# Reordering of the memory K/V projection, key-transpose copies and decode-state work across the DMA, ScalarE, VectorE and TensorE streams

A Trainium2 kernel in raw Bass, reviewed for correctness before it was run.

## The reference

~~~python
import math
import jax, jax.numpy as jnp
from jax import lax
import numpy as np
D_MODEL = 1024
BATCH = 1
SEQ = 1024
DEPTH = 1
DEC_BATCH = 8
DEC_SEQ = 4
PAST_LEN = 8192
PAGE_SIZE = 128
D_MIX = D_MODEL
D_POOL = D_MIX // 4
POOL_WINDOWS = (2, 4, 8, 16)
N_POOL_GROUPS = len(POOL_WINDOWS)
POOL_GW = D_POOL // N_POOL_GROUPS
POOL_BUF = max(POOL_WINDOWS) - 1
D_SSM = D_MIX - D_POOL
SSM_HEADDIM = 64
SSM_HEADS = D_SSM // SSM_HEADDIM
SSM_GROUPS = 2
SSM_HPG = SSM_HEADS // SSM_GROUPS
SSM_STATE = 128
CONV_W = 4
CONV_DIM = D_SSM + 2 * SSM_GROUPS * SSM_STATE
CHUNK = 128
D_IN = D_POOL + D_SSM + CONV_DIM + SSM_HEADS
N_MEM = 256
MEM_HEADS = 4
MEM_HD = D_MODEL // MEM_HEADS
D_FF = 2816
EPS = 1e-6
kernel_name = 'hybrid_pool_ssd_macaron_decode_step'
def rmsnorm(x, g):
    xf = x.astype(jnp.float32)
    y = xf * lax.rsqrt(jnp.mean(xf * xf, axis=-1, keepdims=True) + EPS)
    return (y * g.astype(jnp.float32)).astype(x.dtype)
def swiglu(h, w_gate, w_up, w_down):
    return (jax.nn.silu(h @ w_gate) * (h @ w_up)) @ w_down
def pool_mix(u, buf, start_pos, w_pool, pool_scale):
    b, t, _ = u.shape
    ext = jnp.concatenate([buf, u], axis=1)
    cs = jnp.cumsum(ext.astype(jnp.float32), axis=1)
    cs = jnp.concatenate([jnp.zeros_like(cs[:, :1]), cs], axis=1)
    pos = start_pos + jnp.arange(t)
    means = []
    for g, w in enumerate(POOL_WINDOWS):
        sl = slice(g * POOL_GW, (g + 1) * POOL_GW)
        hi = cs[:, POOL_BUF + 1:POOL_BUF + 1 + t, sl]
        lo = cs[:, POOL_BUF + 1 - w:POOL_BUF + 1 - w + t, sl]
        cnt = jnp.minimum(pos + 1, w).astype(jnp.float32)
        means.append((hi - lo) / cnt[None, :, None])
    mean = jnp.concatenate(means, axis=-1).astype(u.dtype)
    p = (mean - u).reshape(b, t, N_POOL_GROUPS, POOL_GW)
    out = jnp.einsum('btgc,gcd->btgd', p, w_pool).reshape(b, t, D_POOL) * pool_scale
    return out, ext[:, -POOL_BUF:]
def causal_conv(xbc, conv_buf, conv_w, conv_b):
    t = xbc.shape[1]
    ext = jnp.concatenate([conv_buf, xbc], axis=1)
    out = sum(ext[:, k:k + t] * conv_w[k] for k in range(CONV_W)) + conv_b
    return jax.nn.silu(out), ext[:, -(CONV_W - 1):]
def ssd_chunked(x, dt, a, bm, cm, h0, chunk):
    b, t = x.shape[:2]
    nc = t // chunk
    r = lambda z: z.reshape((b, nc, chunk) + z.shape[2:])
    xc, dtc, bc, cc = r(x), r(dt), r(bm), r(cm)
    acs = jnp.cumsum(dtc * a, axis=2)
    seg = acs[:, :, :, None] - acs[:, :, None, :]
    causal = (jnp.arange(chunk)[:, None] >= jnp.arange(chunk)[None, :])[None, None, :, :, None, None]
    decay = jnp.exp(jnp.where(causal, seg, -jnp.inf))
    scores = jnp.einsum('bclgn,bcsgn->bclsg', cc, bc)
    wgt = scores[..., None] * decay * dtc[:, :, None]
    y_diag = jnp.einsum('bclsgk,bcsgkp->bclgkp', wgt, xc)
    decay_end = jnp.exp(acs[:, :, -1:] - acs) * dtc
    states = jnp.einsum('bclgn,bclgk,bclgkp->bcgkpn', bc, decay_end, xc)
    chunk_decay = jnp.exp(acs[:, :, -1])
    def step(h, inp):
        st, dec = inp
        return h * dec[..., None, None] + st, h
    h_last, h_prev = lax.scan(step, h0, (jnp.moveaxis(states, 1, 0), jnp.moveaxis(chunk_decay, 1, 0)))
    h_prev = jnp.moveaxis(h_prev, 0, 1)
    y_off = jnp.einsum('bclgn,bcgkpn,bclgk->bclgkp', cc, h_prev, jnp.exp(acs))
    y = (y_diag + y_off).reshape(b, t, SSM_GROUPS, SSM_HPG, SSM_HEADDIM)
    return y, h_last
def token_mix(h, pool_buf, conv_buf, ssm_h0, start_pos, w_in, conv_w, conv_b, dt_bias, a_log,
              d_skip, ssm_norm, w_pool, pool_scale, w_out):
    b, t, _ = h.shape
    proj = h @ w_in
    u, z, xbc, dt_raw = jnp.split(proj, [D_POOL, D_POOL + D_SSM, D_POOL + D_SSM + CONV_DIM], axis=-1)
    pool_out, new_pool = pool_mix(u, pool_buf, start_pos, w_pool, pool_scale)
    xbc, new_conv = causal_conv(xbc, conv_buf, conv_w, conv_b)
    xs, bm, cm = jnp.split(xbc, [D_SSM, D_SSM + SSM_GROUPS * SSM_STATE], axis=-1)
    xs = xs.reshape(b, t, SSM_GROUPS, SSM_HPG, SSM_HEADDIM)
    bm = bm.reshape(b, t, SSM_GROUPS, SSM_STATE)
    cm = cm.reshape(b, t, SSM_GROUPS, SSM_STATE)
    dt = jax.nn.softplus(dt_raw.astype(jnp.float32) + dt_bias.astype(jnp.float32))
    dt = dt.reshape(b, t, SSM_GROUPS, SSM_HPG)
    a = -jnp.exp(a_log.astype(jnp.float32)).reshape(SSM_GROUPS, SSM_HPG)
    h0 = ssm_h0.astype(jnp.float32).reshape(b, SSM_GROUPS, SSM_HPG, SSM_HEADDIM, SSM_STATE)
    chunk = CHUNK if t % CHUNK == 0 else t
    y, h_last = ssd_chunked(xs, dt, a, bm, cm, h0, chunk)
    y = y + xs * d_skip.reshape(SSM_GROUPS, SSM_HPG, 1)
    y = y.reshape(b, t, D_SSM).astype(h.dtype)
    y = rmsnorm(y * jax.nn.silu(z), ssm_norm)
    out = jnp.concatenate([pool_out, y], axis=-1) @ w_out
    new_ssm = h_last.reshape(b, SSM_HEADS, SSM_HEADDIM, SSM_STATE)
    return out, new_pool, new_conv, new_ssm
def mem_kv(mem, g_mem, w_mem_k, w_mem_v):
    b = mem.shape[0]
    m = rmsnorm(mem, g_mem)
    k = (m @ w_mem_k).reshape(b, N_MEM, MEM_HEADS, MEM_HD)
    v = (m @ w_mem_v).reshape(b, N_MEM, MEM_HEADS, MEM_HD)
    return k, v
def cross_attn(h, k, v, w_xq, w_xo):
    b, t, _ = h.shape
    q = (h @ w_xq).reshape(b, t, MEM_HEADS, MEM_HD)
    s = jnp.einsum('bthd,bmhd->bhtm', q, k).astype(jnp.float32) * (MEM_HD ** -0.5)
    p = jax.nn.softmax(s, axis=-1).astype(v.dtype)
    o = jnp.einsum('bhtm,bmhd->bthd', p, v).reshape(b, t, D_MODEL)
    return o @ w_xo
def layer(x, k_mem, v_mem, pool_buf, conv_buf, ssm_h0, start_pos, lw):
    (g_ffn1, w1_gate, w1_up, w1_down, g_mix, w_in, conv_w, conv_b, dt_bias, a_log, d_skip,
     ssm_norm, w_pool, pool_scale, w_out, g_xq, w_xq, w_xo, g_ffn2, w2_gate, w2_up, w2_down) = lw
    x = x + 0.5 * swiglu(rmsnorm(x, g_ffn1), w1_gate, w1_up, w1_down)
    mix, new_pool, new_conv, new_ssm = token_mix(rmsnorm(x, g_mix), pool_buf, conv_buf, ssm_h0, start_pos,
                                                 w_in, conv_w, conv_b, dt_bias, a_log, d_skip, ssm_norm,
                                                 w_pool, pool_scale, w_out)
    x = x + mix
    x = x + cross_attn(rmsnorm(x, g_xq), k_mem, v_mem, w_xq, w_xo)
    x = x + 0.5 * swiglu(rmsnorm(x, g_ffn2), w2_gate, w2_up, w2_down)
    return x, new_pool, new_conv, new_ssm
def setup_inputs(seed: int = 0) -> dict:
    key = jax.random.key(seed)
    keys = iter(jax.random.split(key, 48))
    f32 = jnp.float32
    L = DEPTH
    def nrm(shape, scale):
        return jax.random.normal(next(keys), shape, f32) * scale
    def gain(shape):
        return 1.0 + 0.05 * jax.random.normal(next(keys), shape, f32)
    d = {}
    d['x_prompt'] = nrm((BATCH, SEQ, D_MODEL), 1.0)
    d['x_sample'] = nrm((DEC_BATCH, DEC_SEQ, D_MODEL), 1.0)
    d['mem_prompt'] = nrm((BATCH, N_MEM, D_MODEL), 1.0)
    d['cache_mem_k'] = nrm((L, DEC_BATCH, N_MEM, MEM_HEADS, MEM_HD), 1.0)
    d['cache_mem_v'] = nrm((L, DEC_BATCH, N_MEM, MEM_HEADS, MEM_HD), 1.0)
    d['state_pool'] = nrm((L, DEC_BATCH, POOL_BUF, D_POOL), 1.0)
    d['state_conv'] = nrm((L, DEC_BATCH, CONV_W - 1, CONV_DIM), 1.0)
    d['state_ssm'] = nrm((L, DEC_BATCH, SSM_HEADS, SSM_HEADDIM, SSM_STATE), 0.5)
    d['g_ffn1'] = gain((L, D_MODEL))
    d['w1_gate'] = nrm((L, D_MODEL, D_FF), D_MODEL ** -0.5)
    d['w1_up'] = nrm((L, D_MODEL, D_FF), D_MODEL ** -0.5)
    d['w1_down'] = nrm((L, D_FF, D_MODEL), D_FF ** -0.5)
    d['g_mix'] = gain((L, D_MODEL))
    d['w_in'] = nrm((L, D_MODEL, D_IN), D_MODEL ** -0.5)
    d['conv_w'] = nrm((L, CONV_W, CONV_DIM), CONV_W ** -0.5)
    d['conv_b'] = nrm((L, CONV_DIM), 0.02)
    dt0 = jnp.exp(jax.random.uniform(next(keys), (L, SSM_HEADS), f32, math.log(1e-3), math.log(1e-1)))
    d['dt_bias'] = dt0 + jnp.log(-jnp.expm1(-dt0))
    d['a_log'] = jnp.log(jax.random.uniform(next(keys), (L, SSM_HEADS), f32, 1.0, 16.0))
    d['d_skip'] = gain((L, SSM_HEADS))
    d['ssm_norm'] = gain((L, D_SSM))
    d['w_pool'] = nrm((L, N_POOL_GROUPS, POOL_GW, POOL_GW), POOL_GW ** -0.5)
    d['pool_scale'] = 0.5 + 0.1 * jax.random.normal(next(keys), (L, D_POOL), f32)
    d['w_out'] = nrm((L, D_MIX, D_MODEL), D_MIX ** -0.5)
    d['g_mem'] = gain((L, D_MODEL))
    d['w_mem_k'] = nrm((L, D_MODEL, D_MODEL), D_MODEL ** -0.5)
    d['w_mem_v'] = nrm((L, D_MODEL, D_MODEL), D_MODEL ** -0.5)
    d['g_xq'] = gain((L, D_MODEL))
    d['w_xq'] = nrm((L, D_MODEL, D_MODEL), D_MODEL ** -0.5)
    d['w_xo'] = nrm((L, D_MODEL, D_MODEL), D_MODEL ** -0.5)
    d['g_ffn2'] = gain((L, D_MODEL))
    d['w2_gate'] = nrm((L, D_MODEL, D_FF), D_MODEL ** -0.5)
    d['w2_up'] = nrm((L, D_MODEL, D_FF), D_MODEL ** -0.5)
    d['w2_down'] = nrm((L, D_FF, D_MODEL), D_FF ** -0.5)
    d['g_final'] = gain((D_MODEL,))
    return d
def reference(x_prompt, x_sample, mem_prompt, cache_mem_k, cache_mem_v, state_pool, state_conv, state_ssm,
              g_ffn1, w1_gate, w1_up, w1_down, g_mix, w_in, conv_w, conv_b, dt_bias, a_log, d_skip,
              ssm_norm, w_pool, pool_scale, w_out, g_mem, w_mem_k, w_mem_v, g_xq, w_xq, w_xo,
              g_ffn2, w2_gate, w2_up, w2_down, g_final):
    bp = x_prompt.shape[0]
    hp, hs = x_prompt, x_sample
    mk_p, mv_p, pool_p, conv_p, ssm_p = [], [], [], [], []
    pool_s, conv_s, ssm_s = [], [], []
    for l in range(DEPTH):
        lw = (g_ffn1[l], w1_gate[l], w1_up[l], w1_down[l], g_mix[l], w_in[l], conv_w[l], conv_b[l],
              dt_bias[l], a_log[l], d_skip[l], ssm_norm[l], w_pool[l], pool_scale[l], w_out[l],
              g_xq[l], w_xq[l], w_xo[l], g_ffn2[l], w2_gate[l], w2_up[l], w2_down[l])
        k_p, v_p = mem_kv(mem_prompt, g_mem[l], w_mem_k[l], w_mem_v[l])
        zero_pool = jnp.zeros((bp, POOL_BUF, D_POOL), x_prompt.dtype)
        zero_conv = jnp.zeros((bp, CONV_W - 1, CONV_DIM), x_prompt.dtype)
        zero_ssm = jnp.zeros((bp, SSM_HEADS, SSM_HEADDIM, SSM_STATE), jnp.float32)
        hp, pb, cb, sb = layer(hp, k_p, v_p, zero_pool, zero_conv, zero_ssm, 0, lw)
        mk_p.append(k_p)
        mv_p.append(v_p)
        pool_p.append(pb)
        conv_p.append(cb)
        ssm_p.append(sb)
        hs, pb2, cb2, sb2 = layer(hs, cache_mem_k[l], cache_mem_v[l], state_pool[l], state_conv[l],
                                  state_ssm[l], PAST_LEN, lw)
        pool_s.append(pb2)
        conv_s.append(cb2)
        ssm_s.append(sb2)
    y_prompt = rmsnorm(hp, g_final)
    y_sample = rmsnorm(hs, g_final)
    return (y_prompt, y_sample, jnp.stack(mk_p), jnp.stack(mv_p), jnp.stack(pool_p), jnp.stack(conv_p),
            jnp.stack(ssm_p), jnp.stack(pool_s), jnp.stack(conv_s), jnp.stack(ssm_s))
_drawn_inputs = setup_inputs
def setup_inputs(seed=0):
    import zlib
    import numpy as np
    out = dict(_drawn_inputs(seed))
    spreads = {}
    factors = {'d_skip': 3.27, 'g_xq': 8.0, 'g_ffn2': 3.847}
    for name, (base, spread) in spreads.items():
        noise = np.random.default_rng([zlib.crc32(name.encode()), seed]).standard_normal(out[name].shape)
        drawn = base * np.exp(spread * noise) if base else spread * noise
        out[name] = __import__('jax').numpy.asarray(drawn.astype(out[name].dtype))
    for name, factor in factors.items():
        out[name] = (out[name] * factor).astype(out[name].dtype)
    return out
~~~

## The kernel before

This version passed the check below.

Parts that the change does not touch are left out, as marked.

~~~python
from contextlib import ExitStack
import concourse.bass as bass
from concourse import mybir
F32 = mybir.dt.float32
F32R = mybir.dt.float32r
I32 = mybir.dt.int32
ALU = mybir.AluOpType
ACT = mybir.ActivationFunctionType
AX = mybir.AxisListType
P = 128
D = 1024
KT = D // P
SEQ = 1024
NB = 8
SL = 4
NS = NB * SL
T = SEQ + NS
TN = T // 3
NT = 3
LASTP = SEQ - 2 * TN
DFF = 2816
FT = DFF // P
CHUNKS = FT // 2
EPS = 1e-6
D_POOL, D_SSM, CONV_DIM, HEADS, HD, ST = 256, 768, 1280, 12, 64, 128
HG = HEADS // 2
CH = SEQ // P
Y_MID = (1, 3, 5)
YT = D_SSM // P
WINDOWS = (2, 4, 8, 16)
PBUF = 15
NMEM, MH, MHD = 256, 4, 256
ATT_SCALE = MHD ** -0.5
NHT = SEQ // P * MH
N_END, DG_END = 9, 45
S_MAX, S_SOFT, S_SCALE, S_BACK, S_VALUES, S_OUT, S_TURN = 17, 18, 19, 21, 22, 30, 31
G1, GMIX, GMEM, GXQ, GF2, GFIN, CW, CB, GSSM, PSC = 0, 8, 16, 24, 32, 40, 48, 88, 98, 104
NPAR = 106
U_F1, U_IN, U_MEM, U_KV, U_OUT, U_XQ, U_XO, U_F2 = 0, 66, 84, 86, 102, 110, 118, 126
U_END = U_F2 + 3 * FT
IN_BLOCKS = list(range(8, 18)) + [0, 1] + list(range(2, 8))
DT_TILES = ((0, 3 * P), (3 * P, 3 * P), (6 * P, T - 6 * P))
NORM_SUBS = ((0, 128), (128, 128), (256, 96))
TURNS = ((0, 0), (1, 0), (0, 1), (1, 1), (0, 2), (1, 2))
# ... lines 45 to 51 left out
def build(nc, A, O):
    ctx = ExitStack()
    with ctx:
# ... lines 55 to 61 left out
        KTB = KT * T * 4
# ... lines 63 to 109 left out
        NPRE = 3 + SEQ + NB * 7
# ... lines 111 to 117 left out
        NUE = PBUF + SEQ + NB * (PBUF + SL)
# ... lines 119 to 176 left out
        NTT = SEQ // P + 1
# ... lines 178 to 208 left out
        bank = [ctx.enter_context(nc.psum_tensor(f"bank{i}", [P, 512], F32)) for i in range(8)]
        x_spill = nc.dram_tensor("x_spill", [P, KT, T], F32).ap()
        kT_spill = nc.dram_tensor("kT_spill", [P, KT, NMEM], F32).ap()
        acs_row = nc.dram_tensor("acs_row", [CH * HEADS, P], F32).ap()
        eacs_row = nc.dram_tensor("eacs_row", [CH * HEADS, P], F32).ap()
        def sem(name):
            return ctx.enter_context(nc.semaphore(name))
# ... lines 216 to 306 left out
        def slot_of(w):
            return 2 + (w - U_KV) % 4 if U_KV <= w < U_OUT else w % 6
        def stat_index(v, n):
            return 3 * (1, 3, 4).index(v) + n
# ... lines 311 to 315 left out
        def wait_slot(eng, w, i):
            if isinstance(i, int):
                w, i = w + 6 * i, 0
                if U_KV <= w < U_OUT:
                    j = w - U_KV
                    if j < 4:
                        eng.wait_ge(p_ready, (48, 54)[j // 2])
# ... lines 323 to 349 left out
        def _(eng):
# ... lines 351 to 432 left out
                                      tails[SL * b:SL * b + SL, s, P:2 * P]).then_inc(tail_d[s], 16)
            unit(U_IN + 6, wv["w_in"][:, :, IN_BLOCKS[6] * P:(IN_BLOCKS[6] + 1) * P])
            for k in range(7, 18):
                unit(U_IN + k, wv["w_in"][:, :, IN_BLOCKS[k] * P:(IN_BLOCKS[k] + 1) * P])
                if k % 2 and k < 17:
                    tail_out(k - 7)
                    tail_out(k - 6)
            mp = A["mem_prompt"].rearrange("a (t p) d -> p (a t) d", p=P)
            for t in range(2):
                unit(U_MEM + t, mp[:, t:t + 1, :])
            tail_out(10)
            tail_out(11)
            def kv_unit(j):
                half, k = j // 4 % 2, j % 4 * 2
                unit(U_KV + j, wv[("w_mem_k", "w_mem_v")[j // 8]][:, k:k + 2, 512 * half:512 * half + 512])
            def kv_out(hv):
                eng.wait_ge(kv_ev, 2 * hv + 2)
                out = O[("mem_k_prompt", "mem_v_prompt")[hv // 2]].rearrange("l a (t p) h d -> p (l a t) (h d)", p=P)
                eng.dma_start(out[:, :, 512 * (hv % 2):512 * (hv % 2) + 512], kst[:, :, :]).then_inc(s_kvout, 16)
            def kt_out(h):
                for p_ in range(2):
                    eng.wait_ge(kt_copied, 2 * h + p_ + 1)
                    eng.dma_start(kT_spill[:, 4 * h + 2 * p_:4 * h + 2 * p_ + 2, :], kts[p_][:, :, :]).then_inc(s_ktout, 16)
            def dec_load(q_):
                eng.dma_start(dec[(q_ - 1) % 3][:, :, :].rearrange("p h l -> p (h l)"),
                              acs_row.rearrange("r l -> (r l)")[HEADS * P * (q_ - 1):HEADS * P * q_].partition_broadcast(P))\
                   .then_inc(s_x[(q_ - 1) % 3], 16)
            def cea_load(q_):
                eng.dma_start(cea[q_ % 2][:, :, :].rearrange("p h l -> p (h l)"),
                              eacs_row.rearrange("r l -> (r l)")[P * HEADS * (q_ - 1):P * HEADS * q_].partition_broadcast(P))\
                   .then_inc(s_x[3], 16)
            def h0_load(b):
                if b >= 4:
                    eng.wait_ge(s_h0[b % 4], 16)
                eng.dma_start(h0[:, b, :, :], h0_in[:, YT * b:YT * b + YT, :]).then_inc(s_h0[b % 4], 16)
            for j in range(4):
                kv_unit(j)
            eng.wait_ge(p_ready, 54)
            for j in range(4, 12):
                kv_unit(j)
                h0_load(j - 4)
                if j == 8:
                    eng.wait_ge(acs_c, 1)
                    eng.dma_start(acs_row[:, :], acsT[:, :]).then_inc(s_x[4], 16)
                    eng.dma_start(eacs_row[:, :], eacsT[:, :]).then_inc(s_x[4], 16)
                if j == 7:
                    kv_out(0)
                    kt_out(0)
            kv_unit(12)
            kv_out(1)
            kt_out(1)
            for j in (13, 14, 15):
                kv_unit(j)
            kv_out(2)
            for k in range(2):
                unit(U_OUT + k, wv["w_out"][:, :, k * P:(k + 1) * P])
            eng.wait_ge(s_h0n, YT)
            eng.dma_start(h0_out[:, 0:4 * YT, :], h0[:, 0:4, :, :].rearrange("p b j n -> p (b j) n")).then_inc(s_h0[0], 16)
            eng.wait_ge(s_x[4], 48)
            eng.wait_ge(yo_ready, NB)
            eng.wait_ge(s_ktout, 64)
            dec_load(1)
            dec_load(2)
            kv_out(3)
            for j in range(YT):
                eng.wait_ge(s_h0n, YT + j + 1)
                eng.dma_start(h0_out.rearrange("p (b j) n -> p b j n", j=YT)[:, 4:8, j, :], h0[:, 4:8, j, :])\
                   .then_inc(s_h0o, 16)
                if j == 1:
                    eng.wait_ge(s_h0[0], 48)
                    dec_load(3)
            cea_load(2)
            for k in (2, 3):
                unit(U_OUT + k, wv["w_out"][:, :, k * P:(k + 1) * P])
            for q_ in range(2, CH):
                eng.wait_ge(yd_ready, q_)
                eng.wait_ge(c_ready, 2 * (q_ - 1))
                cea_load(q_ + 1)
                if q_ + 2 <= CH:
                    dec_load(q_ + 2)
                if q_ == 6:
                    for k in (4, 5):
                        unit(U_OUT + k, wv["w_out"][:, :, k * P:(k + 1) * P])
            for n in range(2):
                eng.wait_ge(c_sum, (4, 7)[n])
                eng.dma_start(x[:, 0:YT, cols(n)], x_spill[:, 0:YT, cols(n)]).then_inc(s_back[n], 16)
            eng.wait_ge(s_hoc, 1)
            eng.dma_start(O["ssm_prompt"].rearrange("l a (j e) d n -> (e d) (l a j) n", e=2), hout[:, :, :])\
               .then_inc(s_hout, 16)
            eng.wait_ge(c_sum, CH + 1)
            eng.dma_start(x[:, 0:YT, cols(2)], x_spill[:, 0:YT, cols(2)]).then_inc(s_back[2], 16)
# ... lines 524 to 688 left out
        def _(eng):
            c = [0]
            def hi_unit(u0, j, i):
                w = u0 + j
                if isinstance(i, int) and w + 6 * i >= U_END:
# ... lines 694 to 697 left out
            def hi_pair(w):
                hi_unit(w, 0, 0)
                hi_unit(w, 1, 0)
            def link(ins):
                c[0] += 1
# ... lines 703 to 710 left out
            def x_evac(t):
                M = P if t < 8 else NS
# ... lines 713 to 715 left out
            def r_square(t):
                M = P if t < 8 else NS
# ... lines 718 to 729 left out
            def ffn(u0, f, i):
                for t in range(6):
                    ffn_turn(f, i, t)
                    if t == 0:
                        hi_unit(u0, 4, i)
                        hi_unit(u0, 5, i)
                    if t >= 4:
                        hi_unit(u0, 2 * t - 2, i)
                        hi_unit(u0, 2 * t - 1, i)
            def ffn_last_split(u0, f, v, base_, g):
                i = CHUNKS - 1
# ... lines 741 to 745 left out
                for t in range(4):
                    ffn_turn(f, i, t)
                    if t == 0:
                        hi_unit(u0, 4, i)
                        hi_unit(u0, 5, i)
                split(0)
                ffn_turn(f, i, 4)
                hi_unit(u0, 6, i)
                hi_unit(u0, 7, i)
                ffn_turn(f, i, 5)
                hi_unit(u0, 8, i)
                hi_unit(u0, 9, i)
                split(1)
                split(2)
            def ffn_last_rows(u0, f, base_):
                i = CHUNKS - 1
                for t in range(4):
                    ffn_turn(f, i, t)
                    if t == 0:
                        hi_unit(u0, 4, i)
                        hi_unit(u0, 5, i)
                for n in range(2):
                    eng.wait_ge(f_x, base_ - 24 + 8 * (n + 1))
# ... lines 769 to 787 left out
            eng.wait_ge(tr_act, 3)
            hi_unit(U_F1, 0, 0)
            for k in range(4):
                norm_hi(0, k, x, G1)
            hi_unit(U_F1, 1, 0)
            eng.wait_ge(tr_dve, 3)
            for k in range(4, KT):
                norm_hi(0, k, x, G1)
            x_evac(3)
            r_square(0)
            hi_unit(U_F1, 2, 0)
            r_square(1)
            hi_unit(U_F1, 3, 0)
            r_square(2)
            x_evac(4)
# ... lines 803 to 811 left out
            r_square(5)
            hi_unit(U_F1, 4, 0)
            hi_unit(U_F1, 5, 0)
            x_evac(7)
            ffn_turn(0, 0, 1)
# ... lines 817 to 829 left out
            for t in (4, 5):
                ffn_turn(0, 0, t)
                hi_unit(U_F1, 2 * t - 2, 0)
                hi_unit(U_F1, 2 * t - 1, 0)
            with eng.Fori(1, CHUNKS - 1) as i:
                ffn(U_F1, 0, i)
# ... lines 836 to 857 left out
            for pair in range(9):
# ... lines 859 to 875 left out
                for n in range(NT):
# ... lines 877 to 880 left out
                    if (pair, n) == (8, 1):
                        hi_pair(U_KV)
                    if pair >= 6:
                        for mm in range(2):
# ... lines 885 to 893 left out
            def kv_evict(hv):
                eng.wait_ge(kv_used, 4 * hv + 4)
                eng.wait_ge(m_rs, 1)
                if hv in (1, 2):
                    eng.wait_ge(kt_ready, 2 * hv)
                wait(eng, s_kvout, 16 * hv)
                for t in range(2):
                    eng.activation(kst[:, t, :], bank[6 + t][:, :], ACT.Copy, scale=nrm[:, 1, t:t + 1]).then_inc(kv_ev, 1)
            hi_unit(U_KV, 2, 0)
            eng.wait_ge(s_dexp, 1)
            link(eng.activation(ser[2][:, :, :], ser[1][:, :, :], ACT.Exp, scale=-1.0))
            eng.sem_inc(s_dexp, 1)
            link(eng.activation(expa[:, :, :], alog[:, :, :], ACT.Exp))
            eng.sem_inc(s_dexp, 1)
            hi_unit(U_KV, 3, 0)
            hi_unit(U_KV, 4, 0)
            kv_evict(0)
            eng.wait_ge(s_dec, 1)
            np_ = 8 * HEADS
            B7 = bank[3]
            fl = lambda t: t[:, :, :].rearrange("p c h -> p (c h)")
            link(eng.activation(acsT[:, :], bank[4][0:np_, 0:P], ACT.Copy))
            link(eng.activation(eacsT[:, :], acsT[:, :], ACT.Exp))
            eng.sem_inc(acs_c, 1)
            link(eng.activation(fl(dedt)[:, 0:np_], B7[:, np_:2 * np_], ACT.Exp))
            link(eng.activation(fl(cd)[:, 0:np_], B7[:, 2 * np_:3 * np_], ACT.Exp))
            link(eng.activation(fl(dedt)[0:NS, np_:np_ + HEADS], B7[0:NS, 3 * np_:3 * np_ + HEADS], ACT.Exp))
            link(eng.activation(ea_s[:, :, :].rearrange("p j t -> p (j t)"), bank[5][:, 0:YT * (NS + NB)], ACT.Exp))
            eng.sem_inc(s_dece, 1)
            for j in range(2):
                eng.wait_ge(t1, j + 1)
                eng.activation(xb[:, 512 * j:512 * j + 512], bank[j][0:NS, :], ACT.Copy).then_inc(t1_ev, 1)
            hi_unit(U_KV, 5, 0)
            eng.wait_ge(s_dec, 2)
            eng.activation(acs[:, :, :].rearrange("p c h -> p (c h)"), bank[4][:, P:P + np_], ACT.Copy)\
               .then_inc(acs_c, 1)
            eng.wait_ge(seg_ready, 1)
            eng.activation(ew[:, 0:HEADS * NS], bank[3][0:NS, 0:HEADS * NS], ACT.Exp).then_inc(e_done, 1)
            for j in (6, 7, 8):
                hi_unit(U_KV, j, 0)
            for b in range(NB):
                eng.wait_ge(s_h0t, 2 * b + 1)
                wait(eng, yo_ready, b - 1)
                eng.activation(h0T[:, b % 2, 0:512], bank[(0, 3)[b % 2]][:, :], ACT.Copy).then_inc(s_h0a, 1)
                if b == 0:
                    kv_evict(1)
                if b == 3:
                    kv_evict(2)
                if b < 7:
                    hi_unit(U_KV, 9 + b, 0)
            eng.wait_ge(yo_ready, NB)
            eng.activation(yb[:, :], bank[2][:, 0:3 * HD], ACT.Copy).then_inc(yc_done, 1)
            kv_evict(3)
            hi_pair(U_OUT)
            def decays(q_):
                d_ = dec[(q_ - 1) % 3]
                eng.wait_ge(s_x[(q_ - 1) % 3], 32 + 16 * ((q_ - 1) // 3 + 1))
                for g in range(2):
                    for h in range(HG * g, HG * g + HG):
                        ins = eng.activation(d_[:, h, :], d_[:, h, :], ACT.Relu, bias=acs[:, q_ - 1, h:h + 1], scale=-1.0)
                    link(ins)
                    eng.activation(d_[:, HG * g:HG * g + HG, :], d_[:, HG * g:HG * g + HG, :], ACT.Exp, scale=-1.0).then_inc(e_done, 1)
            def take_b(q_):
                eng.wait_ge(xd_ready, 2 + q_)
                wait(eng, st_ready, q_ - 2)
                if q_ == 2:
                    eng.wait_ge(s_h0st, 2 * YT)
                eng.activation(btok[q_ % 2][:, :, :].rearrange("p g n -> p (g n)"), bank[1][:, 256:512], ACT.Copy).then_inc(t1_ev, 1)
            def y_square(q_):
                M, tok = chunk(q_)[1:]
                eng.wait_ge(y_ev, q_ + 1)
                if q_ == 0:
                    eng.wait_ge(g_done, 1)
                eng.activation(z[:, :, tok], xs[:, :, tok], ACT.Square).then_inc(r_sq, 1)
            eng.wait_ge(s_h0x, 2)
            eng.wait_ge(xd_ready, 2)
            for j in range(YT):
                for e in range(2):
                    half = slice(64 * e, 64 * e + 64)
                    ins = eng.activation(dsk[half, j, :], ident[half, half], ACT.Copy, scale=dskip[half, j:j + 1])
            link(ins)
            take_b(1)
            eng.wait_ge(acs_c, 2)
            decays(1)
            for q_ in range(1, CH + 1):
                if q_ < CH:
                    decays(q_ + 1)
                    take_b(q_ + 1)
                y_square(q_ - 1)
                if q_ in (2, 4):
                    hi_unit(U_OUT, q_ // 2 + 1, 0)
            def pool_hi(n):
                eng.activation(h_hi[:, 0:2, cols(n)], pool_out[:, :, cols(n)], ACT.Copy).then_inc(po_hi, 1)
            eng.wait_ge(st_ready, CH)
            pool_hi(0)
# ... lines 989 to 1061 left out
            def y_out(t):
                M = P if t < 8 else NS
# ... lines 1064 to 1069 left out
        def _(eng):
# ... lines 1071 to 1083 left out
            def norm_sum(v, n):
# ... lines 1085 to 1087 left out
                eng.tensor_tensor(sq[:, 0, :], sq[:, 0, :], sq[:, 1, :], ALU.add).then_inc(n_sum, 1)
            def w_split(u, i=0):
                w = u + 6 * i
                if isinstance(w, int) and w >= U_END:
# ... lines 1092 to 1095 left out
            def w_pair(w):
                w_split(w)
                w_split(w + 1)
            def norm_rs(v, n):
                w, sl = stat_index(v, n), slice(3 * n, 3 * n + 3)
# ... lines 1101 to 1118 left out
            def x_evac(t):
                M = P if t < 8 else NS
# ... lines 1121 to 1166 left out
            def ffn_head(u0, f, i):
                w_split(u0 + 2, i)
                w_split(u0 + 3, i)
                ffn_gate(f, i, 0)
                ffn_up(f, i, 0)
                ffn_gate(f, i, 1)
                ffn_mid(f, i, 0)
                ffn_up(f, i, 1)
                w_split(u0 + 4, i)
                w_split(u0 + 5, i)
                for t in (2, 3):
                    ffn_gate(f, i, t)
                    ffn_mid(f, i, t - 1)
                    ffn_up(f, i, t)
            def ffn_tail(u0, f, i, low=None):
# ... lines 1182 to 1188 left out
                ffn_up(f, i, 4)
                w_split(u0 + 6, i)
                ffn_gate(f, i, 5)
                ffn_mid(f, i, 4)
                w_split(u0 + 7, i)
                ffn_up(f, i, 5)
                for n in (1, 2):
# ... lines 1196 to 1208 left out
            x_evac(2)
            w_split(U_F1)
            eng.wait_ge(tr_dve, 3)
            for k in range(4):
                norm_lo(0, 0, k, x, G1)
            w_split(U_F1 + 1)
            for k in range(4, KT):
                norm_lo(0, 0, k, x, G1)
            x_evac(3)
            x_evac(4)
            w_split(U_F1 + 2)
            w_split(U_F1 + 3)
            x_stats(0)
            x_evac(5)
# ... lines 1223 to 1228 left out
            ffn_mid(0, 0, 0)
            w_split(U_F1 + 4)
            w_split(U_F1 + 5)
            ffn_up(0, 0, 1)
            x_stats(1)
# ... lines 1234 to 1257 left out
            ffn_up(0, last, 4)
            w_split(U_F1 + 6, last)
            ffn_gate(0, last, 5)
            ffn_mid(0, last, 4)
            w_split(U_F1 + 7, last)
            ffn_up(0, last, 5)
            for m in range(KT):
# ... lines 1265 to 1341 left out
            evict_in(0, 1, 1)
            w_split(U_F1 + 8, last)
            w_split(U_F1 + 9, last)
            norm_rs(1, 2)
            norm_factors(1, 2)
# ... lines 1347 to 1407 left out
            for i in range(2):
# ... lines 1409 to 1413 left out
                L = NUE
# ... lines 1415 to 1456 left out
            for n in range(NT):
# ... lines 1458 to 1461 left out
                if n == 1:
                    w_pair(U_KV)
                    eng.wait_ge(r_sq, 11)
                    link(eng.tensor_scalar(nrm[:, 0, 0:2], nrm[:, 3, 0:2], 1.0 / D, EPS, ALU.mult, ALU.add))
# ... lines 1466 to 1477 left out
            eng.sem_inc(s_dexp, 1)
            w_split(U_KV + 2)
            link(eng.tensor_scalar(mx[:, :, :], raw[:, :, :], 0.0, None, ALU.max))
            eng.wait_ge(s_dexp, 2)
# ... lines 1482 to 1485 left out
            link(eng.tensor_scalar(qq[:, :, :], zz[:, :, :], 1.0 / 17, None, ALU.mult))
            w_split(U_KV + 3)
            for k in (15, 13, 11, 9, 7, 5, 3):
                link(eng.scalar_tensor_tensor(out=qq[:, :, :], in0=qq[:, :, :], scalar=1.0 / k, in1=zz[:, :, :],
# ... lines 1490 to 1498 left out
            eng.sem_inc(s_decd, 1)
            w_split(U_KV + 4)
            eng.wait_ge(s_dece, 1)
            link(eng.tensor_tensor(dedt[0:NS, 8, :], dedt[0:NS, 8, :], dt_[0:NS, 8, :], ALU.mult))
# ... lines 1503 to 1527 left out
                                       bc(upper[:, :].unsqueeze(1), [P, 2, P]), ALU.mult))
                eng.sem_inc(sm_done, 1)
            def weigh(q_):
                for g in range(2):
                    eng.wait_ge(e_done, 2 * q_ + g)
                    e3 = dec[(q_ - 1) % 3][:, g * HG:(g + 1) * HG, :]
                    eng.tensor_tensor(e3, e3, bc(sm[q_ % 2][:, g, :].unsqueeze(1), [P, HG, P]), ALU.mult).then_inc(wg_ready, 1)
            def scale_c(q_):
                eng.wait_ge(s_x[3], 32 + 16 * (q_ - 1))
                for g in range(2):
                    c3 = cea[q_ % 2][:, g * HG:(g + 1) * HG, :]
                    eng.tensor_tensor(c3, c3, bc(bcT[:, 2 + g, (q_ - 1) * P:q_ * P].unsqueeze(1), [P, HG, P]), ALU.mult)\
                       .then_inc(c_ready, 1)
            def gate_chunk(q_):
                tok = chunk(q_)[2]
                a, b = (bank[i] for i in y_pair(q_))
                eng.wait_ge(yd_ready, q_ + 1)
                link(eng.tensor_tensor(xs[:, 0:4, tok], a[:, :].rearrange("p (j l) -> p j l", j=4), z[:, 0:4, tok], ALU.mult))
                link(eng.tensor_tensor(xs[:, 4:6, tok], b[:, 0:256].rearrange("p (j l) -> p j l", j=2), z[:, 4:6, tok], ALU.mult))
                eng.sem_inc(y_ev, 1)
            def update_state(q_):
                tail_ = bank[y_pair(q_ + 1)[1]][:, 256:512]
                eng.wait_ge(st_ready, q_)
                if q_ > 1:
                    eng.wait_ge(hc_ready, q_ - 1)
                    link(eng.tensor_tensor(hT[:, 0:512], hc[:, 0:512], bank[7][:, :], ALU.add))
                    link(eng.tensor_tensor(hT[:, 512:768], hc[:, 512:768], tail_, ALU.add))
                else:
                    link(eng.tensor_copy(hT[:, 0:512], bank[7][:, :]))
                    link(eng.tensor_copy(hT[:, 512:768], tail_))
                eng.sem_inc(h_upd, 1)
            def kt_copy(h):
                for p_ in range(2):
                    eng.wait_ge(kt_ready, 2 * h + p_ + 1)
                    if h:
                        eng.wait_ge(s_ktout, 16 * (p_ + 1))
                    elif p_:
                        for s in range(2):
                            eng.wait_ge(tail_d[s], 16 * (2 * 5 + 9))
                    eng.tensor_copy(kts[p_][:, :, :].rearrange("p a b -> p (a b)"), bank[(2, 4)[p_]][:, :]).then_inc(kt_copied, 1)
            eng.wait_ge(s_mask, 1)
            tri = up_s[:, 0:NS]
            eng.tensor_tensor(ud[:, 0:HEADS * NS].rearrange("p (h l) -> p h l", h=HEADS), bc(tri.unsqueeze(1), [NS, HEADS, NS]),
                              bc(dta[0:NS, 8, :].unsqueeze(2), [NS, HEADS, NS]), ALU.mult).then_inc(ud_ready, 1)
            w_split(U_KV + 5)
            kt_copy(0)
            tok = slice(SEQ, T)
            eng.wait_ge(sc_ready, 1)
            link(eng.tensor_tensor(sm_s[:, 0:2 * NS].rearrange("p (g l) -> p g l", g=2),
                                   bank[0][0:NS, 0:2 * NS].rearrange("p (g l) -> p g l", g=2),
                                   bc(tri.unsqueeze(1), [NS, 2, NS]), ALU.mult))
            eng.sem_inc(sm_done, 1)
            for g in range(2):
                eng.wait_ge(e_done, 1)
                e3 = ew[:, g * HG * NS:(g + 1) * HG * NS].rearrange("p (h l) -> p h l", h=HG)
                eng.tensor_tensor(e3, e3, bc(sm_s[:, g * NS:(g + 1) * NS].unsqueeze(1), [NS, HG, NS]), ALU.mult)\
                   .then_inc(wg_ready, 1)
            w_split(U_KV + 6)
            eng.wait_ge(yd_ready, 1)
            for g in range(2):
                link(eng.tensor_copy(ytok[:, 384 * g:384 * g + 384], y_bank(g)[0:NS, 0:384]))
            eng.sem_inc(yc_done, 1)
            w_pair(U_KV + 7)
            eng.wait_ge(yt_ready, 1)
            for j in range(YT):
                ins = eng.scalar_tensor_tensor(out=xs[:, j, tok], in0=xs[:, j, tok], scalar=dskip[:, j:j + 1],
                                               in1=bank[5][:, NS * j:NS * j + NS], op0=ALU.mult, op1=ALU.add)
            link(ins)
            for g in range(2):
                eng.tensor_tensor(bx[:, g, :, :],
                                  bc(xb[:, D_SSM + P * g:D_SSM + P * g + P].unsqueeze(1), [NS, NB, P]),
                                  bc(up_s[:, NS:NS + NB].unsqueeze(2), [NS, NB, P]), ALU.mult).then_inc(s_h0x, 1)
            def add_state(i):
                half, j = i // YT, i % YT
                bs = slice(4 * half, 4 * half + 4)
                eng.wait_ge(s_h0st, i + 1)
                eng.wait_ge(h0_sc, 4 * half + 4)
                eng.tensor_tensor(h0[:, bs, j, :], h0[:, bs, j, :],
                                  bx_bank(i)[:, :].rearrange("p (b n) -> p b n", b=4), ALU.add).then_inc(s_h0n, 1)
            for b in range(NB):
                eng.wait_ge(s_h0t, 2 * b + 2)
                wait(eng, yo_ready, b - 1)
                eng.tensor_copy(h0T[:, b % 2, 512:768], bank[(1, 4)[b % 2]][:, 0:256]).then_inc(s_h0d, 1)
                if b == 0:
                    kt_copy(1)
                if b > 4:
                    add_state(2 * (b - 5) + 1)
                if b < 7:
                    w_split(U_KV + 9 + b)
                if b >= 4:
                    add_state(2 * (b - 4))
            eng.wait_ge(yt_ready, 2)
            t3 = hT[:, 0:YT * NS].rearrange("p (j t) -> p j t", j=YT)
            for c_, q_, p0, p1, x_ in ((192, 0, 0, P, 0), (320, 1, 0, P, 2), (0, 0, 0, HD, 1), (0, 1, HD, P, 1)):
                ins = eng.tensor_tensor(t3[p0:p1, x_:YT:3, :],
                                        bank[2][p0:p1, c_:c_ + P].rearrange("p (g h t) -> p g h t", g=2, h=2)[:, :, q_, :],
                                        ea_s[p0:p1, x_:YT:3, 0:NS], ALU.mult)
            link(ins)
            link(eng.tensor_tensor(xs[:, :, tok], xs[:, :, tok], t3, ALU.add))
            eng.sem_inc(y_ev, 1)
            take_x(1)
            for i in range(7, 2 * YT):
                add_state(i)
# ... lines 1631 to 1637 left out
            for q_ in range(1, CH + 1):
# ... lines 1639 to 1646 left out
                if q_ in (2, 4):
                    w_split(U_OUT + q_ // 2 + 1)
            def pool_low(n):
                eng.wait_ge(po_hi, 7 + n)
# ... lines 1651 to 1860 left out
            ffn_up(1, 0, 1)
            w_split(U_F2 + 4)
            w_split(U_F2 + 5)
            norm_factors(4, 1)
            ffn_gate(1, 0, 2)
# ... lines 1866 to 1877 left out
            def y_out(t):
                M = P if t < 8 else NS
# ... lines 1880 to 1928 left out
        def _(eng):
# ... lines 1930 to 1945 left out
            def x_turn(t):
                M = P if t < 8 else NS
# ... lines 1948 to 1956 left out
            def x_spread(g):
                eng.wait_ge(x_dg, 3 * g + 3)
                wait(eng, x_rb, g)
                for c_ in range(3):
                    M = P if 3 * g + c_ < 8 else NS
# ... lines 1962 to 2000 left out
            FXB = (0, 24 * CHUNKS + 48)
# ... lines 2002 to 2124 left out
            def dt_turn(c_):
                eng.wait_ge(dt_copied, c_ + 1)
                a, w_ = DT_TILES[c_]
                for t in range(a // P, (a + w_ + P - 1) // P):
                    M = min(P, T - t * P)
# ... lines 2130 to 2161 left out
            def kv_half(j, kk):
                hv, s = j // 4, slot_of(U_KV + j)
                if kk == 0:
                    eng.wait_ge(w_ready, U_KV + j + 1)
                    if j % 4 == 0:
                        wait(eng, kv_ev, 2 * hv)
# ... lines 2168 to 2273 left out
            eng.wait_ge(s_dece, 1)
            eng.matmul(bank[3][0:NS, 0:HEADS * NS], be_s[:, :], ud[:, 0:HEADS * NS], start=True, stop=True).then_inc(seg_ready, 1)
            key_turn(0)
            scores_bc(0)
            kv_unit(5)
            tok = slice(SEQ, T)
            eng.wait_ge(e_done, 1)
            eng.wait_ge(xd_ready, 1)
            for h in range(HEADS):
                if h % HG == 0:
                    eng.wait_ge(wg_ready, h // HG + 1)
                mm = eng.matmul(y_bank(h // HG)[0:NS, HD * (h % HG):HD * (h % HG) + HD], ew[:, NS * h:NS * h + NS],
                                xdt_s[:, h, :], start=True, stop=True)
            mm.then_inc(yd_ready, 1)
            kv_unit(6)
            eng.wait_ge(yc_done, 1)
            for j in range(YT):
                mm = eng.transpose(bank[5][:, NS * j:NS * j + NS], ytok[:, P * j:P * j + P], ident[0:NS, 0:NS])
            mm.then_inc(yt_ready, 1)
            kv_unit(7)
            eng.wait_ge(sm_done, 1)
            def turn_state(b):
                eng.wait_ge(s_h0[b % 4], 16 * (b // 4 + 1))
                if b == 1:
                    eng.wait_ge(kt_copied, 4)
                wait(eng, s_h0a, b - 1)
                wait(eng, s_h0d, b - 1)
                for j in range(YT):
                    bk = bank[((0, 1), (3, 4))[b % 2][j // 4]]
                    mm = eng.transpose(bk[:, P * (j % 4):P * (j % 4) + P], h0[:, b, j, :], ident[:, :])
                    if j in (3, 5):
                        mm.then_inc(s_h0t, 1)
            def new_state(i):
                half, j = i // YT, i % YT
                if i == 0:
                    eng.wait_ge(s_h0x, 2)
                    eng.wait_ge(xd_ready, 2)
                wait(eng, s_h0n, i if i <= YT else i - 2)
                eng.matmul(bx_bank(i)[:, :], xde_s[:, 2 * j:2 * j + 2, :].rearrange("p a b -> p (a b)"),
                           bx[:, j // 3, 4 * half:4 * half + 4, :].rearrange("p a b -> p (a b)"), start=True,
                           stop=True).then_inc(s_h0st, 1)
            turn_state(0)
            for b in range(NB):
                if b == 0:
                    key_turn(1)
                kv_half(8 + b, 0)
                if b >= 4:
                    new_state(2 * (b - 4))
                kv_half(8 + b, 1)
                if b + 1 < NB:
                    turn_state(b + 1)
                eng.wait_ge(s_h0a, b + 1)
                eng.wait_ge(s_h0d, b + 1)
                if b == 0:
                    eng.wait_ge(s_mask, 2)
                for g in range(2):
                    for half in range(2):
                        c_, p_ = 384 * g + 192 * half, NS * (2 * g + half)
                        mm = eng.matmul(bank[2][p_:p_ + NS, 0:192], cm[:, g, NS * b:NS * b + NS], h0T[:, b % 2, c_:c_ + 192],
                                        start=b == 0, stop=b == NB - 1)
                mm.then_inc(yo_ready, 1)
                if 4 <= b < 7:
                    new_state(2 * (b - 4) + 1)
            turn_x(1)
            eng.wait_ge(yc_done, 2)
            for c_, a in ((192, 0), (320, 64)):
                eng.transpose(bank[2][:, c_:c_ + P], yb[:, a:a + P], ident[:, :])
            for p_, a in ((0, P), (HD, 0)):
                mm = eng.matmul(bank[2][p_:p_ + HD, 0:P], yb[:, a:a + HD], ident[:, :], start=True, stop=True)
            mm.then_inc(yt_ready, 1)
            for i in range(7, 2 * YT):
                new_state(i)
                if i == 8:
                    scores_bc(1)
            def chunk_y(q_):
                a, b = (bank[i] for i in y_pair(q_))
                tok = chunk(q_)[2]
                wait(eng, y_ev, q_ - 1)
                if q_ < 3:
                    eng.wait_ge(s_h0n, 2 * YT)
                if q_ == 1:
                    eng.wait_ge(kv_ev, 8)
                    eng.wait_ge(e_done, 3)
                eng.wait_ge(xd_ready, 2 + q_)
                wait(eng, h_upd, q_ - 1)
                for j in range(YT):
                    o = a[:, P * j:P * j + P] if j < 4 else b[:, P * (j - 4):P * (j - 4) + P]
                    heads = [(2 * j + e, o[64 * e:64 * e + 64, :]) for e in range(2)]
                    for e in range(2):
                        half = slice(64 * e, 64 * e + 64)
                        eng.matmul(o[half, :], dsk[half, j, :], xs[half, j, tok], start=True, stop=False)
                    if j % 3 == 0:
                        eng.wait_ge(wg_ready, 2 * q_ + j // 3 + 1)
                    for h, oh in heads:
                        mm = eng.matmul(oh, xdt[q_ % 2][:, h, :], dec[(q_ - 1) % 3][:, h, :], start=False, stop=q_ == 1)
# ... lines 2369 to 2412 left out
            def y_spread(g):
# ... lines 2414 to 2417 left out
                for c_ in range(3):
                    M = P if 3 * g + c_ < 8 else NS
# ... lines 2420 to 2536 left out
            def y_half(t, h):
                M = P if t < 8 else NS
# ... lines 2539 to 2556 left out
            def y_stat(group):
                for c_, t in enumerate((range(5), range(5, 9))[group]):
                    M = P if t < 8 else NS
# ... lines 2560 to 2590 left out
_INS = ['x_prompt', 'x_sample', 'mem_prompt', 'cache_mem_k', 'cache_mem_v', 'state_pool', 'state_conv', 'state_ssm',
# ... lines 2592 to 2594 left out
_OUTS = [('y_prompt', (1, SEQ, D)), ('y_sample', (NB, SL, D)), ('mem_k_prompt', (1, 1, NMEM, MH, MHD)),
# ... lines 2596 to 2599 left out
def kernel(**inputs):
# ... lines 2601 to 2606 left out
    for name in _INS:
        a = _np.ascontiguousarray(inputs[name])
        arrays[f"in_{name}_dram"] = a
        ins[name] = nc.dram_tensor(f"in_{name}_dram", a.shape, _mybir.dt.from_np(a.dtype), kind="ExternalInput").ap()
    for name, shape in _OUTS:
        outs[name] = nc.dram_tensor(f"out_{name}_dram", shape, _mybir.dt.float32, kind="ExternalOutput").ap()
# ... lines 2613 to 2616 left out
~~~

## The change

The change shortens the stretch where the memory key/value projection is interleaved with the decode-side SSM work. Weight unit 8 and the decay rows are issued before the first key/value write-outs. VectorE splits unit 6 early and copies the transposed keys only after it has released the decode-side product to TensorE. ScalarE prepares unit 12 before it evicts the third K/V half. TensorE fills its wait for that eviction with the next state transpose and the first state update.

~~~diff
--- before.py
+++ after.py
@@ -474,9 +474,9 @@
                 if j == 8:
                     eng.wait_ge(acs_c, 1)
                     eng.dma_start(acs_row[:, :], acsT[:, :]).then_inc(s_x[4], 16)
                     eng.dma_start(eacs_row[:, :], eacsT[:, :]).then_inc(s_x[4], 16)
-                if j == 7:
+                if j == 8:
                     kv_out(0)
                     kt_out(0)
             kv_unit(12)
             kv_out(1)
@@ -936,12 +936,12 @@
                 wait(eng, yo_ready, b - 1)
                 eng.activation(h0T[:, b % 2, 0:512], bank[(0, 3)[b % 2]][:, :], ACT.Copy).then_inc(s_h0a, 1)
                 if b == 0:
                     kv_evict(1)
+                if b < 7:
+                    hi_unit(U_KV, 9 + b, 0)
                 if b == 3:
                     kv_evict(2)
-                if b < 7:
-                    hi_unit(U_KV, 9 + b, 0)
             eng.wait_ge(yo_ready, NB)
             eng.activation(yb[:, :], bank[2][:, 0:3 * HD], ACT.Copy).then_inc(yc_done, 1)
             kv_evict(3)
             hi_pair(U_OUT)
@@ -1569,9 +1569,9 @@
             tri = up_s[:, 0:NS]
             eng.tensor_tensor(ud[:, 0:HEADS * NS].rearrange("p (h l) -> p h l", h=HEADS), bc(tri.unsqueeze(1), [NS, HEADS, NS]),
                               bc(dta[0:NS, 8, :].unsqueeze(2), [NS, HEADS, NS]), ALU.mult).then_inc(ud_ready, 1)
             w_split(U_KV + 5)
-            kt_copy(0)
+            w_split(U_KV + 6)
             tok = slice(SEQ, T)
             eng.wait_ge(sc_ready, 1)
             link(eng.tensor_tensor(sm_s[:, 0:2 * NS].rearrange("p (g l) -> p g l", g=2),
                                    bank[0][0:NS, 0:2 * NS].rearrange("p (g l) -> p g l", g=2),
@@ -1581,9 +1581,9 @@
                 eng.wait_ge(e_done, 1)
                 e3 = ew[:, g * HG * NS:(g + 1) * HG * NS].rearrange("p (h l) -> p h l", h=HG)
                 eng.tensor_tensor(e3, e3, bc(sm_s[:, g * NS:(g + 1) * NS].unsqueeze(1), [NS, HG, NS]), ALU.mult)\
                    .then_inc(wg_ready, 1)
-            w_split(U_KV + 6)
+            kt_copy(0)
             eng.wait_ge(yd_ready, 1)
             for g in range(2):
                 link(eng.tensor_copy(ytok[:, 384 * g:384 * g + 384], y_bank(g)[0:NS, 0:384]))
             eng.sem_inc(yc_done, 1)
@@ -2315,13 +2315,16 @@
             turn_state(0)
             for b in range(NB):
                 if b == 0:
                     key_turn(1)
+                if b == 4:
+                    turn_state(b + 1)
+                    new_state(0)
                 kv_half(8 + b, 0)
-                if b >= 4:
+                if b > 4:
                     new_state(2 * (b - 4))
                 kv_half(8 + b, 1)
-                if b + 1 < NB:
+                if b + 1 < NB and b != 4:
                     turn_state(b + 1)
                 eng.wait_ge(s_h0a, b + 1)
                 eng.wait_ge(s_h0d, b + 1)
                 if b == 0:
~~~

## The check

The check is the build for the chip, then a run in the instruction-level simulator with its race detector on. The run must end, and the outputs must be finite and agree with the reference within bounds. The ways it can end:

A. it passes
B. a data race: two accesses to the same memory (SBUF, PSUM or DRAM) that nothing orders, a PSUM bank conflict among them
C. a semaphore race: a wait that different increments can meet, or an increment or clear that is not ordered with a wait and can change what the wait sees
D. deadlock or hang: instructions wait on each other for ever, whether the build finds the cycle, the simulator stops, or the run times out
E. NaN or inf turns up in an output or on the way
F. wrong values: finite, but they differ from the reference by more than the check allows
G. a read of memory that was never written or still holds another tile's data, or an access out of bounds
H. the build refuses the kernel: no space, an operand or instruction that the hardware rules do not allow, or a check of the builder such as low-precision accumulation
I. the chip stops the program with an error

## The review, before the run

The change only moves existing instructions. Each moved item can therefore fail in two ways: a new wait cycle, or a lost ordering that the old position gave for free.

**DMA queue.** `kv_out(0)` and `kt_out(0)` now follow `kv_unit(8)`, `h0_load(4)` and the two row stores.
- The KV slots are `2 + (w - U_KV) % 4`, so unit 8 reuses unit 4's slot. That needs TensorE's unit 4, which needs `w_split(U_KV + 4)` and `kv_evict(0)`. Neither depends on the first write-outs.
- `acs_c >= 1` comes from ScalarE right after `kv_evict(0)`.
- `kt_out(0)` still precedes `kv_unit(9)`. Unit 9 is first wanted by `hi_unit(U_KV, 9 + b, 0)` at b = 0, after VectorE has passed `kt_copy(0)`.
- `kv_evict(1)` waits for `s_kvout` 16, and `kv_out(0)` needs only `kv_ev` 2. There is no cycle.
- `h0_load(4)` still waits for `s_h0[0]` 16, and all h0 loads sit behind `p_ready` 54.
- The totals of `s_kvout`, `s_ktout`, `s_x[4]` and `s_h0` are unchanged, and so is the increment order within each.

**VectorE, unit 6.** `w_split(U_KV + 6)` now comes before the `sc_ready` wait.
- It needs `hi_unit` 6, which ScalarE runs after `seg_ready` and `e_done`.
- The segment matmul needs `ud`, which VectorE writes before `w_split(U_KV + 5)`. It needs nothing that comes after unit 6.
- Unit 6 reuses unit 2's slot, long finished. The split order stays 5, 6, 7, 8, so the `w_ready` thresholds keep their meaning.

**VectorE, `kt_copy(0)`.** It now follows both `wg_ready` increments.
- Before, a TensorE wait on `wg_ready` also implied that banks 2 and 4 had been read. That implication is gone for the matmuls into `y_bank(h // HG)`.
- If `y_bank` names bank 2 or 4, TensorE would overwrite keys that VectorE is still copying. Its definition is not shown.
- The visible usage points elsewhere. Bank 1 is free once `t1_ev` is done. Bank 3 is free after `e_done`, which TensorE waits for explicitly just before these matmuls. Bank 5 is also free.
- The code waits on `kt_copied` by name where a transpose bank is reused (`if b == 1: eng.wait_ge(kt_copied, 4)`), and there is no such wait before the y matmuls.
- `key_turn(1)` rewrites banks 2 and 4. TensorE has by then waited for `yc_done` 1, which VectorE raises after `kt_copy(0)`, so that reuse stays ordered.
- `kts` is refilled only after `s_ktout` 16 and 32, as before.

**ScalarE, b = 3.** `hi_unit` 12 needs DMA unit 12, hence TensorE's unit 8 at b = 0. It does not need `kv_evict(2)`. The eviction needs `kv_used` 12 (unit 11, at b = 3), `kt_ready` 4 and `s_kvout` 32. TensorE's `kv_half(12, 0)` still waits for `kv_ev` 6, so banks 6 and 7 stay protected.

**TensorE, b = 4.**
- `turn_state(5)` waits for `s_h0a` 4 and `s_h0d` 4. Both come from the b = 3 copies: `s_h0a` from ScalarE's, which it issues before `hi_unit` 12 and `kv_evict(2)`, and `s_h0d` from VectorE's. Banks 3 and 4 are then free.
- `if b + 1 < NB and b != 4` stops a second call, so `s_h0t` still reaches 2b + 2 in order (12 after b = 5's transpose).
- `new_state(0)` waits for `s_h0x` 2 and `xd_ready` 2. VectorE raises `s_h0x` after its bank 5 reads.
- Banks 0, 1, 3 and 4 hold transposes, 2 holds the off-state sums, and 6 and 7 hold K/V. That leaves bank 5 for `bx_bank(0)`.
- `b > 4` gives updates 2, 4, 6. With 0 moved up and 1, 3, 5 at the tail, each index runs once and in order. `new_state(1)` waits for `s_h0n` 1 from `add_state(0)` in VectorE's b = 4 trip.

Shapes, dtypes, initial writes and arithmetic are untouched.

The place that deserves least trust is `kt_copy(0)` after `wg_ready`, against the banks behind `y_bank`.

Chances: A 79, B 10, C 2, D 4, E 1, F 2, G 1, H 0.5, I 0.5.

Forecast: A

## The result

The version failed with a semaphore race.

~~~text
SemaphoreRace: DVE (I-3810) waits for semaphore $126 s_ktout >= 16, which can be met by SP (I-425) (incremented it to 16) and also by SP (I-427) (incremented it to 32): on hardware the wait may pass after either.
~~~

## The repair

A later version passed the same check. Against the failing version:

~~~diff
--- before.py
+++ after.py
@@ -1554,19 +1554,19 @@
                     link(eng.tensor_tensor(hT[:, 512:768], hc[:, 512:768], tail_, ALU.add))
                 else:
                     link(eng.tensor_copy(hT[:, 0:512], bank[7][:, :]))
                     link(eng.tensor_copy(hT[:, 512:768], tail_))
                 eng.sem_inc(h_upd, 1)
             def kt_copy(h):
                 for p_ in range(2):
                     eng.wait_ge(kt_ready, 2 * h + p_ + 1)
                     if h:
-                        eng.wait_ge(s_ktout, 16 * (p_ + 1))
+                        eng.wait_ge(s_ktout, 32)
                     elif p_:
                         for s in range(2):
                             eng.wait_ge(tail_d[s], 16 * (2 * 5 + 9))
                     eng.tensor_copy(kts[p_][:, :, :].rearrange("p a b -> p (a b)"), bank[(2, 4)[p_]][:, :]).then_inc(kt_copied, 1)
             eng.wait_ge(s_mask, 1)
             tri = up_s[:, 0:NS]
             eng.tensor_tensor(ud[:, 0:HEADS * NS].rearrange("p (h l) -> p h l", h=HEADS), bc(tri.unsqueeze(1), [NS, HEADS, NS]),
                               bc(dta[0:NS, 8, :].unsqueeze(2), [NS, HEADS, NS]), ALU.mult).then_inc(ud_ready, 1)
             w_split(U_KV + 5)
~~~

## Why

**The wait and its increments.** In the printed lines, `s_ktout` is raised only by `kt_out`. `kt_out(0)` issues two DMAs, from `kts[0]` and then `kts[1]`, and each adds 16. SP waits for `kt_copied` before each one, but it never waits for the first DMA to finish before issuing the second. Both can therefore be in flight together.

The only printed VectorE wait for 16 on it is in `kt_copy(1)`, at `p_` = 0: `eng.wait_ge(s_ktout, 16 * (p_ + 1))`. By then `kt_copy(0)` has raised `kt_copied` to 2, so SP is free to issue both DMAs. The count of 16 can come from the first DMA or be met with the second one's help. This is the reported pair, "incremented it to 16" and "incremented it to 32".

**Why the earlier version passed with the same wait.** The likely reason is an ordering supplied by a later load. `kt_out(0)` used to run at `j == 7`, before `kv_unit(8)` on the same SP queue. VectorE splits unit 8 in `w_pair(U_KV + 7)`, ahead of the loop that holds `kt_copy(1)`. A VectorE that had seen unit 8 arrive had therefore seen a DMA issued after both key stores. If a later DMA's completion on the queue covers the earlier ones, `s_ktout` already stood at 32 and the wait for 16 decided nothing.

The change turned `if j == 7:` into `if j == 8:`. `kt_out(0)` now follows `kv_unit(8)`, `h0_load(4)` and both row stores. The next load is unit 9. VectorE splits it with `w_split(U_KV + 9 + b)` at b = 0, which stands after `kt_copy(1)` in the same trip. As far as the printed lines show, nothing VectorE sees before its wait now comes after the key stores, so the weak threshold is exposed.

**The repair.** The single line `eng.wait_ge(s_ktout, 32)` removes the fault. Before `kt_copy(1)` only two DMAs have raised the semaphore. The third needs `kt_copied` 3, which VectorE raises after this wait. So 32 can be reached only when both stores have fully completed.

It also settles the second trip. There, `kt_out(1)`'s first DMA may already be adding to the count, but VectorE has already seen 32.

This is a cure and does not merely silence the check. The cost is that the first copy waits for both stores. It cannot deadlock on the second store, whose one wait after the first store is `kt_copied` 2 from `kt_copy(0)`.

The repair keeps every moved line of the change. The ScalarE move, the early `w_split(U_KV + 6)` and the TensorE moves at b = 4 do not touch `s_ktout`. Moving `kt_copy(0)` later only delays the two stores, and it still precedes the split of unit 8.

**Not settled.** The detector's rule for DMAs of one queue is not shown, and the waits inside `w_split` are among the lines left out. That the `j == 8` line alone exposes the race is inferred from the code order. Restoring only `j == 7` was not run.

## On a chip

It could do harm on a chip on some runs. The Trainium skill's page "DMA: Bandwidth & Descriptors" says a DMA's 16 is made of separate increments from up to 16 engines, and that early completions of a second DMA sharing the semaphore can fill the first one's count. VectorE could then overwrite parts of `kts[0]` that the first store has not yet read, leaving wrong keys in `kT_spill`; no chip run is shown.

## The review in hindsight

The review put C at 2. The step that went wrong is "`kts` is refilled only after `s_ktout` 16 and 32, as before." It took the threshold 16 to mean that the first store had finished, and "as before" to mean that the surroundings which made this true were unchanged.

It also closed the DMA queue with "The totals of `s_kvout`, `s_ktout`, `s_x[4]` and `s_h0` are unchanged, and so is the increment order within each." Totals and issue order do not show that one DMA has finished before the next adds to the same count. `kt_out` has no wait on `s_ktout` between the two DMAs its loop issues, and that was readable in the printed code.

The other half of the fault was also in its hands. It noted that `kt_out(0)` now stands between `kv_unit(8)` and `kv_unit(9)`, but used this only to rule out a wait cycle. Asking which later load VectorE sees before `kt_copy(1)` would have given unit 8 before the change and none after it.

Its least-trusted place, `kt_copy(0)` against the banks behind `y_bank`, was not what the tool reported.

## What to carry to other kernels

When two DMAs that raise one semaphore can be in flight together, a wait for 16 does not mean that the first has finished. Check that the threshold is the full count of every DMA that may have raised the semaphore by then, earlier ones included (a DMA whose issue waits for the counted ones to finish may be left out), or that each DMA in flight has its own semaphore.

When a DMA is moved past another on its queue, look for waits that held only because a later load had already been seen. Matching totals and an unchanged issue order do not show that such a wait is still safe.
